# A change to a kernel

A Trainium2 kernel in Tile. Each change is traced through the code before it is run; then its result is given, and at the end why.

## The inputs

From the reference program:

~~~python
D_MODEL = 1024
BATCH = 1
SEQ = 1024
DEPTH = 2
CHUNK = 64
N_EVEN = (DEPTH + 1) // 2
N_ODD = DEPTH // 2
EPS = 1e-6
S5_WIDTH = D_MODEL
S5_GROUP = 16
S5_GROUPS = S5_WIDTH // S5_GROUP
S5_STATE = 64
RET_HEADS = 8
RET_DK = D_MODEL // (2 * RET_HEADS)
RET_DV = D_MODEL // RET_HEADS
RET_QK = RET_HEADS * RET_DK
RET_WIDTH = RET_HEADS * RET_DV
ROPE_BASE = 10000.0
AB_IN = 2 * S5_WIDTH + 2 * RET_QK + 2 * RET_WIDTH
AB_MIX = S5_WIDTH + RET_WIDTH
CONV_WIDTH = D_MODEL
CONV_K = 31
C_IN = 3 * CONV_WIDTH
kernel_name = 'hybrid_s5_retention_conformer_conv'
_drawn_inputs = setup_inputs
def setup_inputs(seed: int = 0) -> dict:
    key = jax.random.key(seed)
    ks = jax.random.split(key, 24)
    f32 = jnp.float32
    nrm = lambda k, shape, s: jax.random.normal(k, shape, f32) * s
    G, N, H = S5_GROUPS, S5_STATE, S5_GROUP
    a_re = -0.5 + nrm(ks[4], (N_EVEN, G, N), 0.01)
    a_im = math.pi * jnp.arange(N, dtype=f32)[None, None, :] + nrm(ks[5], (N_EVEN, G, N), 0.01)
    log_dt = jax.random.uniform(ks[6], (N_EVEN, G), f32, math.log(1e-3), math.log(1e-1))
    return {
        'x': nrm(ks[0], (BATCH, SEQ, D_MODEL), 1.0),
        'norm_g': 1.0 + nrm(ks[1], (DEPTH, D_MODEL), 0.01),
        'final_g': 1.0 + nrm(ks[2], (D_MODEL,), 0.01),
        'w_in_ab': nrm(ks[3], (N_EVEN, D_MODEL, AB_IN), D_MODEL ** -0.5),
        's5_a_re': a_re,
        's5_a_im': a_im,
        's5_log_dt': log_dt,
        's5_b_re': nrm(ks[7], (N_EVEN, G, N, H), (2.0 * H) ** -0.5),
        's5_b_im': nrm(ks[8], (N_EVEN, G, N, H), (2.0 * H) ** -0.5),
        's5_c_re': nrm(ks[9], (N_EVEN, G, H, N), (2.0 * N) ** -0.5),
        's5_c_im': nrm(ks[10], (N_EVEN, G, H, N), (2.0 * N) ** -0.5),
        's5_d': nrm(ks[11], (N_EVEN, S5_WIDTH), 1.0),
        's5_glu_w': nrm(ks[12], (N_EVEN, S5_WIDTH, S5_WIDTH), S5_WIDTH ** -0.5),
        's5_glu_b': nrm(ks[13], (N_EVEN, S5_WIDTH), 0.01),
        'w_out_ab': nrm(ks[14], (N_EVEN, AB_MIX, D_MODEL), AB_MIX ** -0.5),
        'w_in_c': nrm(ks[15], (N_ODD, D_MODEL, C_IN), D_MODEL ** -0.5),
        'conv_w': nrm(ks[16], (N_ODD, CONV_K, CONV_WIDTH), CONV_K ** -0.5),
        'conv_b': nrm(ks[17], (N_ODD, CONV_WIDTH), 0.01),
        'conv_ln_g': 1.0 + nrm(ks[18], (N_ODD, CONV_WIDTH), 0.01),
        'conv_ln_b': nrm(ks[19], (N_ODD, CONV_WIDTH), 0.01),
        'w_out_c': nrm(ks[20], (N_ODD, CONV_WIDTH, D_MODEL), CONV_WIDTH ** -0.5),
    }
def setup_inputs(seed=0):
    import zlib
    import numpy as np
    out = dict(_drawn_inputs(seed))
    spreads = {}
    factors = {'norm_g': 5.542,
     'final_g': 30.85,
     's5_a_re': 64.0,
     's5_a_im': 50.504,
     's5_log_dt': 51.168,
     's5_b_re': 64.0,
     's5_b_im': 64.0,
     's5_c_re': 64.0,
     's5_c_im': 64.0,
     's5_glu_b': 8.0,
     'conv_b': 8.0,
     'conv_ln_g': 49.534,
     'conv_ln_b': 47.93}
    for name, (base, spread) in spreads.items():
        noise = np.random.default_rng([zlib.crc32(name.encode()), seed]).standard_normal(out[name].shape)
        drawn = base * np.exp(spread * noise) if base else spread * noise
        out[name] = __import__('jax').numpy.asarray(drawn.astype(out[name].dtype))
    for name, factor in factors.items():
        out[name] = (out[name] * factor).astype(out[name].dtype)
    return out
~~~

## The kernel

This version passes the check below. Parts that the changes do not touch are left out, as marked.

~~~python
import math
from contextlib import ExitStack, nullcontext, contextmanager
from itertools import chain
import numpy as np
import concourse.bass as bass
import concourse.tile as tile
from concourse import mybir
from concourse.masks import make_identity
F32 = mybir.dt.float32
F32R = mybir.dt.float32r
I32 = mybir.dt.int32
AF = mybir.ActivationFunctionType
# ... lines 13 to 15 left out
P = 128
D = 1024
T = 1024
KB = 8
HALF = 512
NH = 8
EPS = 1e-6
CONV_K = 31
MAGIC = 12582912.0
N0, HOLD = 5, 1
# ... lines 26 to 33 stand in the diff
V_NG0, V_NG1, V_FG, V_GLUB, V_CB, V_LNG, V_LNB = range(7)
class Halves:
    def __init__(self, tiles):
        self.tiles = [t[:].rearrange("p (k n) -> p k n", k=KB // 2) for t in tiles]
    def __getitem__(self, i):
        p, kb, n = i
        return self.tiles[kb // (KB // 2)][p, kb % (KB // 2), n]
class Trunk:
    TAPS = (5, 5)
    def __init__(self, ctx, tc, A, out, dbg=None):
        self.ctx, self.tc, self.nc, self.A, self.out = ctx, tc, tc.nc, A, out
        self.dbg = dbg or {}
    def pool(self, name, bufs=1, space=None, stack=None, side=None):
        kw = {"space": space} if space is not None else {}
        if side is not None:
            kw["side"] = side
        if space is not DRAM:
# ... lines 51 to 54 left out
        return p.tile([P, HALF], F32, name=name, tag="aux" if aux else "mm")
    def vec(self, which, kb):
        return self.vecs[:, which * KB + kb: which * KB + kb + 1]
    def plan(self):
        A = self.A
# ... lines 60 to 66 stand in the diff
        seq += [((gate(i, 0), gate(i, 1)), f"{c}{i}") for i in range(8) for c in ("Sa", "Sb")]
        seq += [((gate(i, 0), gate(i, 1)), f"{c}{i}") for i in SWEEP2 for c in ("Sc", "Sd")]
        seq += [(A["w_glu"][nb], f"glu{nb}") for nb in range(8)]
        def wo(h):
            return [q for nb in range(8) for q in ((A["w_out"][nb], f"wos{nb}_{h}"),
                                                   (A["w_out"][8 + nb], f"wor{nb}_{h}"))]
        def ab(h):
            return [q for nb in range(8) for q in ((A["w_c"][8 + nb], f"cb{nb}_{h}"),
                                                   (A["w_c"][nb], f"ca{nb}_{h}"))]
        def cg(h, nbs):
            return [(A["w_c"][16 + nb], f"cg{nb}_{h}") for nb in nbs]
        seq += wo(0) + wo(1)[:4] + ab(0) + wo(1)[4:] + cg(0, range(G0)) + ab(1) + cg(0, range(G0, 8))
        seq += cg(1, range(G0))
        seq += [(A["w_out_c"][nb], f"woc{nb}_{h}") for h in range(2) for nb in range(8)]
        self.wseq, self.wissued, self.wgot = seq, {}, 0
        self.low_load, self.early_low = {}, None
        self.wnames, self.lo_d = {n for _, n in seq}, {}
        self.last_part = self.gp = None
    def wnext(self, name, ahead=2):
        assert self.wseq[self.wgot][1] == name, (self.wseq[self.wgot][1], name)
        for i in range(self.wgot, min(self.wgot + ahead + 1, len(self.wseq))):
            if i not in self.wissued:
                self.wissued[i] = self.wload(*self.wseq[i])
        self.wgot += 1
        return self.wissued.pop(self.wgot - 1)
# ... lines 92 to 95 left out
    def wload(self, src, name):
# ... lines 97 to 108 left out
    def wload_again(self, src, name, low):
        nc = self.nc
        wf = self.wp.tile([P, D], F32, name=f"wf_{name}", tag="wf", bufs=3)
        wh = self.wp.tile([P, KB, P], F32R, name=f"wh_{name}", tag="wh", bufs=3)
# ... lines 113 to 116 left out
            tiles = [self.op_tile(self.opA, "A1", f"wl{i}_{name}") for i in range(2)]
# ... lines 118 to 120 left out
        wl = self.wp.tile([P, KB, P], F32R, name=f"wl_{name}", tag="wl", bufs=3)
# ... lines 122 to 124 left out
    def wload_sums(self, src, name):
        nc = self.nc
        v, fl, A, B = nc.vector, "p k n -> p (k n)", slice(0, HALF), slice(HALF, D)
# ... lines 128 to 151 left out
        wh = self.wp.tile([P, KB, P], F32R, name=f"wh_{name}", tag="wh", bufs=3)
        wl = self.wp.tile([P, KB, P], F32R, name=f"wl_{name}", tag="wl", bufs=3)
# ... lines 154 to 158 left out
    def product(self, ps, w, half, x, start):
        wh, wl = w
# ... lines 161 to 166 left out
    def wload_pieces(self, src, name, pieces, lo):
        nc = self.nc
        wf = self.wp.tile([P, D], F32, name=f"wf_{name}", tag="wf", bufs=3)
        wh = self.wp.tile([P, KB, P], F32R, name=f"wh_{name}", tag="wh", bufs=3)
        wl = self.wp.tile([P, KB, P], F32R, name=f"wl_{name}", tag="wl", bufs=3)
# ... lines 172 to 180 left out
    def mm3(self, ps, w, kb, x, start, stop):
        nc = self.nc
        wh, wl = w
        xh, xl = x
        nc.tensor.matmul(ps, wh[:, kb, :], xh, start=start, stop=False)
        nc.tensor.matmul(ps, wh[:, kb, :], xl, start=False, stop=False)
        self.last_mm = nc.tensor.matmul(ps, wl[:, kb, :], xh, start=False, stop=stop)
    def gemm(self, ps, w, xs, hold=None):
        seq = [(w, xs, kb) for kb in range(KB)]
        self.gemm_seq(ps, seq, hold)
    def gemm_seq(self, ps, seq, hold=None):
        with ExitStack() as held:
            for i, (w, xs, kb) in enumerate(seq):
                if hold and i in hold:
                    held.enter_context(self.tc.issue_after(hold[i].ins))
                self.mm3(ps, w, kb, (xs[kb][0][:], xs[kb][1][:]), i == 0, i == len(seq) - 1)
    def op_tile(self, pool, tag, name):
        return pool.tile([P, HALF], F32R, name=name, tag=tag)
    def run(self):
        tc, nc, A = self.tc, self.nc, self.A
        self.ps_mm = self.pool("ps_mm", 3, PSUM)
        self.cp = self.pool("cp")
        self.wp = self.pool("wp")
        self.opA = self.pool("opA", 16)
        self.dram = self.pool("dram", 1, DRAM)
        self.ident = self.cp.tile([P, P], F32, name="ident")
        make_identity(nc, self.ident)
        self.ones = self.cp.tile([P, P], F32, name="ones")
        nc.vector.memset(self.ones[:], 1.0)
        self.ones_r = self.cp.tile([P, P], F32R, name="ones_r")
# ... lines 211 to 218 stand in the diff
        self.u_d = dt("u_d", [8, 8, 16, 8, P])
        self.y_d = dt("y_d", [8, 8, 16, 8, P])
        self.k_d = dt("k_d", [8, 112 + P, P])
        self.gs_d = dt("gs_d", [D, T])
        self.gr_d = dt("gr_d", [D, T])
        self.yn_d = dt("yn_d", [D, T])
        self.yr_d = dt("yr_d", [D, T])
# ... lines 226 to 232 stand in the diff
            with ExitStack() as st:
                self.layer0_front(st)
            with ExitStack() as st:
                self.retention(st)
        with ExitStack() as st:
            self.layer0_back_and_layer1(st)
    def layer0_front(self, st):
        tc, nc, A = self.tc, self.nc, self.A
# ... lines 241 to 244 left out
        xs = [[None] * KB for _ in range(2)]
        self.plan()
        ssum = ev.tile([P, T], F32, name="ssum")
        self.vecs = self.cp.tile([P, 7 * KB], F32, name="vecs")
        xt = {}
        def squares(kb):
# ... lines 251 to 254 left out
            sq = ev.tile([P, T], F32, name=f"sq_{kb}", tag="sq", bufs=2)
# ... lines 256 to 260 left out
        for _ in range(WARM):
            nc.tensor.matmul(idle[:, :P], self.ones[:], self.ones[:], start=True, stop=True)
        acc = [self.bank(f"ss{h}") for h in range(2)]
        for kb in range(KB):
# ... lines 265 to 272 left out
            for h in range(2):
# ... lines 274 to 284 left out
                xl_ins = nc.vector.scalar_tensor_tensor(xl[:], t[:, c], g, xh[:].bitcast(F32),
                                                        op0=ALU.mult, op1=ALU.subtract)
                xs[h][kb] = (xh, xl)
            if kb == KB - 2:
                split = xl_ins
# ... lines 290 to 292 left out
        self.xs = xs
# ... lines 294 to 309 left out
        for h in range(2):
            rp = acc[h]
# ... lines 312 to 315 left out
        def scaled(nb, w, name, cb):
            for h in range(2):
                ps = self.bank(f"mm_{name}_{h}", aux=False)
                self.gemm(ps[:], w, xs[h], {2: r_mm[h]} if nb == 2 else None)
                cb(h, ps)
        self.u_evac = {}
        def u_block(nb):
# ... lines 323 to 331 left out
            else:
                scaled(nb, self.wnext(f"u{nb}"), f"u{nb}", evac)
            nc.sync.dma_start(self.u_d[nb].rearrange("j h g m -> (h g) j m"), ut[:])
        def keys_queries(p):
            w, t = {}, {}
            for nm in "kq":
                w[nm] = self.wnext(f"{nm}{p}")
                t[nm] = uv.tile([P, T], F32, name=f"{nm}raw_{p}", tag="ut", bufs=2)
            for h in range(2):
                c = slice(h * HALF, (h + 1) * HALF)
                for nm in "kq":
                    ps = self.bank(f"mm_{nm}{p}_{h}", aux=False)
                    self.gemm(ps[:], w[nm], xs[h])
                    nc.vector.tensor_tensor(t[nm][:, c], ps[:], self.R[:, c], op=ALU.mult)
                yield
            for nm in "kq":
                nc.sync.dma_start(self.kq_d[nm][p * P:(p + 1) * P], t[nm][:])
        def values(s):
# ... lines 350 to 356 stand in the diff
                        kb = 2 * j + k
                        xh, xl = xs[h][kb]
                        nc.tensor.matmul(pss[b][:], xh[:, o], wh[:, k, :], start=kb == 0, stop=False)
                        nc.tensor.matmul(pss[b][:], xh[:, o], wl[:, k, :], start=False, stop=False)
                        nc.tensor.matmul(pss[b][:], xl[:, o], wh[:, k, :], start=False, stop=kb == KB - 1)
# ... lines 362 to 372 left out
        for nb in range(3):
# ... lines 374 to 384 left out
        for nb in range(5, 8):
# ... lines 386 to 388 left out
        xp = self.pool("xprep", 1, stack=st)
        sums = self.operand_sums(xp)
        for B in range(8):
            self.s5_states(B)
# ... lines 393 to 399 stand in the diff
            for _ in unit:
                pass
            for _ in range(2 * (B > 0)):
# ... lines 403 to 425 stand in the diff
            nc.sync.dma_start(t[:], self.A["xT"][kb, :, c])
            v.scalar_tensor_tensor(t[:], t[:], self.vec(V_NG0, kb), self.R[:, c], op0=ALU.mult, op1=ALU.mult)
            return t
        for i in range(KB // 2):
            a0, a1 = load(i, 0), load(i, 1)
            t1 = xp.tile([P, HALF], F32, name=f"xt1_{i}", tag="f", bufs=5)
            v.tensor_tensor(t1[:], a1[:], a0[:], op=ALU.subtract)
            keep(t1, "t1", i)
            yield
            keep(a0, "a0", i)
            b1 = load(i + KB // 2, 1)
            keep(b1, "b1", i)
            yield
            v.tensor_tensor(a1[:], b1[:], a1[:], op=ALU.subtract)
            keep(a1, "t3", i)
            b0 = load(i + KB // 2, 0)
            keep(b0, "b0", i)
            yield
            v.tensor_tensor(a0[:], a1[:], a0[:], op=ALU.add)
            keep(a0, "t2", i)
# ... lines 446 to 460 stand in the diff
        return dst[k * P:(k + 1) * P]
    def gates_first(self, gp, i):
        nc, v, X = self.nc, self.nc.vector, self.X
        wa = self.wnext(f"Sa{i}")
        x = self.bank(f"mm_g{i}x", aux=False)
        self.product(x, wa, 0, X["a0"], True)
        s1 = gp.tile([P, HALF], F32, name=f"gp1_{i}", tag="p1", bufs=1)
        nc.scalar.copy(s1[:], x[:])
        wb = self.wnext(f"Sb{i}", ahead=1)
        z = self.bank(f"mm_g{i}z", aux=False)
        self.product(z, wb, 1, X["t2"], True)
        def part(q):
# ... lines 473 to 476 left out
            else:
                self.parts[i].append(t)
        part(0)
        self.wahead(2)
        self.product(x, wa, 1, X["b0"], False)
        t = gp.tile([P, HALF], F32, name=f"gc11_{i}", tag="gc", bufs=3)
        nc.scalar.copy(t[:], x[:])
        nc.sync.dma_start(self.gate_rows(i, 0)[:, :HALF], t[:])
        self.product(z, wb, 0, X["t1"], False)
# ... lines 486 to 492 left out
    def gates_second(self, gp, i):
        nc, v, X = self.nc, self.nc.vector, self.X
# ... lines 495 to 514 left out
    def square_sum(self, pool, t, nb, h, key, accs):
# ... lines 516 to 527 left out
        else:
            accs[(key, h)].append(sq[:])
    def chained(self, made, last=None):
        for ins in made:
            if last is not None:
# ... lines 533 to 541 left out
            yield
            self.tc.cur_priority = old
        return cm()
    def token_sums(self, terms):
        terms = [(ps[:, b * 64:(b + 1) * 64], a[:, b * P:(b + 1) * P]) for ps, a in terms
# ... lines 547 to 561 stand in the diff
        self.last_diag = self.nc.vector.tensor_tensor(
            dg, self.ident[:].unsqueeze(1).broadcast_to([P, nb, P]), r4.unsqueeze(2).broadcast_to([P, nb, P]), op=ALU.mult)
        self.last_spread = self.nc.tensor.matmul(ps, self.ones[:], dg.rearrange("p b t -> p (b t)"), start=True, stop=True)
    def rstd(self, parts, pool, name, idle=0):
        nc = self.nc
        n = parts[0].shape[1]
        nb = n // P
# ... lines 569 to 575 left out
        r4 = pool.tile([P, 4], F32, name=f"{name}_r4", tag="r4", bufs=2)[:, :nb]
        self.rsqrt(r4, ps[:, 0:64 * nb].rearrange("p (b x) -> p b x", x=64)[:, :, 0], 1.0 / D)
        rp = self.bank(f"{name}_R")
        with self.tc.issue_after(self.last_idle.ins) if idle else nullcontext():
            self.spread(rp[:, :n], r4, pool, name)
        return rp
    def s5_params(self, sp, tp):
        nc, A = self.nc, self.A
        v = nc.vector
        n_ = [0]
        NP = 32
        def t(shape=(NP,), dt=F32, keep=None):
            n_[0] += 1
            if keep:
                return sp.tile([P, *shape], dt, name=keep)
            return tp.tile([P, *shape], dt, name=f"s5t{n_[0]}", tag=f"s5t_{'x'.join(map(str, shape))}_{dt}",
                           bufs=4 if shape[0] in (3, 4, 8) else 8)
# ... lines 593 to 600 left out
        def load(name, shape, pool=sp):
# ... lines 602 to 653 left out
        q4 = t((2, NP))
# ... lines 655 to 684 left out
        def cmul(orr, oi, ar, ai, brr, bii, shape, eng=v):
            t1, t2, t3, t4 = t(shape), t(shape), t(shape), t(shape)
# ... lines 687 to 728 left out
        with self.tc.issue_after(self.last_phase.ins):
# ... lines 730 to 732 left out
            den, t2 = t(), t()
# ... lines 734 to 753 left out
        gp = nc.gpsimd
# ... lines 755 to 762 left out
    def outer(self, B, o_r, o_i, ar, ai, br, bi, view, op_r=ALU.subtract, op_i=ALU.add):
        gp = self.nc.gpsimd
        for o, op, (a0, b0), (a1, b1) in ((o_r, op_r, (ar, br), (ai, bi)), (o_i, op_i, (ar, bi), (ai, br))):
# ... lines 766 to 771 left out
        gp, v = nc.gpsimd, nc.vector
# ... lines 773 to 791 left out
    def s5_states(self, B):
        nc, w = self.nc, self.s5
        gp, v = nc.gpsimd, nc.vector
# ... lines 795 to 818 left out
        t2, t4 = (fl(self.big(f"m{i}_{B}", "tmpV", 4)) for i in range(2))
        v.tensor_tensor(t2, vi, ts, op=ALU.mult)
        v.tensor_tensor(t4, vr, ts, op=ALU.mult)
        v.tensor_tensor(vr, vr, tc, op=ALU.mult)
        v.tensor_tensor(vi, vi, tc, op=ALU.mult)
        v.tensor_tensor(vr, vr, t2, op=ALU.add)
        v.tensor_tensor(vi, vi, t4, op=ALU.subtract)
# ... lines 826 to 831 left out
        t2, t3 = (self.big(f"d{i}_{B}", "tmpV", 4) for i in range(2))
        v.tensor_tensor(c0(t2), c0(zi), c0(Ts), op=ALU.mult)
        v.tensor_tensor(c0(t3), c0(zr), c0(Ts), op=ALU.mult)
# ... lines 835 to 858 left out
    def s5_out(self, B):
# ... lines 860 to 876 left out
        for g2 in range(2):
            nc.scalar.copy(yb[:].rearrange("p (q g) m -> p q g m", g=2)[:, :, g2, :],
                           ps[g2][:].rearrange("p (q m) -> p q m", q=4))
        nc.sync.dma_start(self.y_d[B].rearrange("i h g m -> (i h) g m"), yb[:])
    def y_pass(self, rp, cb):
        nc = self.nc
        yt = rp.tile([P, 8, P], F32, name=f"yp_{cb}", tag="yp", bufs=1)
        nc.sync.dma_start(yt[:], self.y_d[cb].rearrange("i h g m -> (h g) i m"))
        yn = rp.tile([P, P, 8], F32, name=f"yn_{cb}", tag="ynt", bufs=1)
        nc.scalar.activation(yn[:], yt[:].rearrange("p i m -> p m i"), AF.Gelu_apprx_tanh)
        nc.sync.dma_start(self.yn_d[cb * P:(cb + 1) * P], yn[:].rearrange("p m i -> p (m i)"))
    def retention(self, st):
        nc, A = self.nc, self.A
        rp = self.rp = self.pool("ret", 1, stack=st)
        early = ExitStack()
        rq = self.rq = self.pool("retq", 1, stack=early, side="right")
        gp = self.gp = self.pool("gates", 1, stack=st)
# ... lines 894 to 897 left out
            f()
        self.rk = rq.tile([P, 2, T], F32, name="ropek")
        nc.sync.dma_start(self.rk[:], A["rope_k"])
        self.mask = rp.tile([P, NH, P], F32, name="retmask")
# ... lines 902 to 912 stand in the diff
            K, Q, qadds = self.ret_rotate(pair)
            V = self.ret_values(pair)
            for f in chunks[pair]:
                f()
            with ExitStack() as held:
                if pair:
                    held.enter_context(self.tc.issue_after(self.last_rs.ins))
                for cb in (2 * pair, 2 * pair + 1):
                    self.y_pass(rq, cb)
            def turned():
                if pair == 3:
                    early.close()
                    self.lp = self.pool("l1", side="right")
            self.ret_heads(pair, K, Q, qadds, V, turned)
        for f in chunks[4]:
# ... lines 928 to 935 stand in the diff
            raw = self.rq.tile([P, T], F32, name=f"{nm}raw_{pair}", tag="raw", bufs=2)
            nc.sync.dma_start(raw[:], src)
            swp = self.rq.tile([P, T], F32, name=f"{nm}swp_{pair}", tag="swp", bufs=2)
            o = rp.tile([P, T], F32, name=f"{nm}rot_{pair}", tag=f"{nm}rot", bufs=1)
            for b in range(4):
                s = b ^ 1
                nc.sync.dma_start(swp[32 * b:32 * b + 32, :], src[32 * s:32 * s + 32, :])
            for c in cs:
                nc.gpsimd.tensor_tensor(raw[:, c], raw[:, c], tab[:, 0, c], op=ALU.mult)
            for c in cs:
# ... lines 946 to 952 stand in the diff
    def ret_values(self, pair):
        vt = self.rp.tile([P, 8, 256], F32, name=f"v_{pair}", tag="v", bufs=1)
        self.nc.sync.dma_start(vt[:], self.v_d[:, pair * 256:(pair + 1) * 256].rearrange("(b p) n -> p b n", b=8))
        return lambda p, b, hh: vt[:, b, hh * P:(hh + 1) * P]
    def ret_heads(self, pair, K, Q, qadds, V, turned):
        nc, rp = self.nc, self.rp
        v = nc.vector
        kt = rp.tile([P, 8, P], F32, name=f"kt_{pair}", tag="kt", bufs=1)
        for hf in range(2):
            ps = self.bank(f"ktp{hf}_{pair}")
# ... lines 963 to 965 left out
            kd = self.kdec[:, 2 * pair:2 * pair + 2, :].rearrange("p h d -> p (h d)")
            self.last_kt = v.tensor_tensor(kt[:, 4 * hf:4 * hf + 4, :], ps[:].rearrange("p (b d) -> p b d", b=4),
                                           kd.unsqueeze(1).broadcast_to([P, 4, P]), op=ALU.mult)
        with self.tc.issue_after(self.last_kt.ins):
            for add in qadds:
                add()
        turned()
        S = rp.tile([P, 8, P], F32, name=f"S_{pair}", tag="S", bufs=1)
        for hf in range(2):
            ps = self.bank(f"kv{hf}_{pair}")
            for b4 in range(4):
# ... lines 977 to 979 left out
                for hh in range(2):
                    r = slice(64 * hh, 64 * hh + 64)
                    nc.tensor.matmul(ps[r, b4 * P:(b4 + 1) * P], kt[:, b, r], V(pair, b, hh),
# ... lines 983 to 995 left out
        for hf in range(2):
# ... lines 997 to 1002 left out
            for hh in range(2):
                self.masked[hf] = v.tensor_tensor(
                    sc[hh][:, 4 * hf:4 * hf + 4, :], sps[hh][:].rearrange("p (b i) -> p b i", b=4),
                    self.mask[:, 2 * pair + hh, :].unsqueeze(1).broadcast_to([P, 4, P]), op=ALU.mult)
        gts = []
        for hh in range(2):
            h = 2 * pair + hh
            gts.append(rp.tile([P, T], F32, name=f"grl_{h}", tag="grl", bufs=2))
        todo = []
        for hf in range(2):
            pss = [self.bank(f"ro{hf}_{2 * pair + hh}") for hh in range(2)]
            def products():
# ... lines 1015 to 1021 left out
                for hh in range(2):
                    for b4 in range(4):
                        b = 4 * hf + b4
                        yield nc.tensor.matmul(pss[hh][:, b4 * P:(b4 + 1) * P], sc[hh][:, b, :],
                                               V(pair, b, hh), start=False, stop=b4 == 3)
            last_ro = self.chained(products())
            ons = []
            for hh in range(2):
                h, ps = 2 * pair + hh, pss[hh]
                st6 = rp.tile([P, 4, 6], F32, name=f"st_{h}_{hf}", tag="bst", bufs=2)
                mv = rp.tile([P, 4, 2], F32, name=f"mv_{h}_{hf}", tag="bmv", bufs=2)
                for b4 in range(4):
# ... lines 1034 to 1040 stand in the diff
                                                   rs[:, b4:b4 + 1], op0=ALU.subtract, op1=ALU.mult)
                ons.append(on)
            todo.append(ons)
            for hb in ((), (0, 1))[hf]:
                for hh in (1, 0):
                    tp = self.bank(f"rt{hb}_{2 * pair + hh}")
# ... lines 1047 to 1049 left out
                    nc.scalar.copy(gts[hh][:, c], tp[:])
        for hh in range(2):
            h = 2 * pair + hh
            nc.sync.dma_start(self.yr_d[h * P:(h + 1) * P], gts[hh][:])
    def split(self, src, hi, lo, eng, behind=None):
        self.nc.scalar.copy(hi[:], src)
        with self.tc.issue_after(behind.ins) if behind else nullcontext():
            eng.tensor_tensor(lo[:], src, hi[:].bitcast(F32), op=ALU.subtract)
    def layer0_back_and_layer1(self, st):
        nc, A = self.nc, self.A
        v, gp = nc.vector, nc.gpsimd
        lp = self.lp
# ... lines 1062 to 1066 left out
        def load_split(src, name, halves):
            res = [[], []]
            def put(kb, h, f):
                a, b = (self.op_tile(self.opA, f"A{h}", f"{name}{q}{kb}_{h}") for q in "hl")
                self.split(f, a, b, v, None if halves or h == 0 else self.last_kt if kb < 6 else self.masked[0])
                res[h].append((a, b))
            for h in range(2):
                for kb in range(KB):
                    if halves:
                        f = lp.tile([P, HALF], F32, name=f"{name}f{kb}_{h}", tag="tp", bufs=3)[:]
                        with self.tc.issue_after(ygs[5 + 6 * h].ins):
                            nc.sync.dma_start(f, src[rows(kb), hs(h)])
                        g = lp.tile([P, HALF], F32, name=f"{name}g{kb}_{h}", tag=("cs", "pilot", "cq", "sq")[kb % 4], bufs=1)[:]
# ... lines 1080 to 1083 left out
                    else:
                        f = lp.tile([P, HALF], F32, name=f"{name}f{kb}_{h}", tag="u", bufs=5)[:]
                        nc.sync.dma_start(f, src[rows(kb), hs(h)])
                    put(kb, h, f)
            return res
        hgb = self.cp.tile([P, KB], F32, name="hgb")
        v.tensor_scalar(hgb[:], self.vecs[:, V_GLUB * KB:(V_GLUB + 1) * KB], 0.5, None, op0=ALU.mult)
        ys_in = load_split(self.yn_d, "y", False)
        ys = [[None] * KB for _ in range(2)]
        ws, ygs = {}, []
        order = [(n, h) for h in range(2) for n in range(2)]
        order += [(n, h) for n in range(2, 6) for h in range(2)] + [(6, 0), (7, 0), (6, 1), (7, 1)]
# ... lines 1096 to 1102 stand in the diff
            nc.scalar.activation(yg[:], yg[:], AF.Silu)
# ... lines 1104 to 1110 stand in the diff
            nc.scalar.mul(a[:], sg[:], 0.5)
            glu_end = v.scalar_tensor_tensor(b[:], sg[:], 0.5, a[:].bitcast(F32), op0=ALU.mult, op1=ALU.subtract)
            ys[h][nb] = (a, b)
        yr = load_split(self.yr_d, "yr", True)
        hx = [None, None]
        accs = {}
        def w_out(h, nbs):
            for nb in nbs:
                xt = lp.tile([P, HALF], F32, name=f"xr{nb}_{h}", tag="ld", bufs=2)
                nc.sync.dma_start(xt[:], A["xT"][nb, :, hs(h)])
                ws = self.wnext(f"wos{nb}_{h}")
                wr = self.wnext(f"wor{nb}_{h}")
                ps = self.bank(f"mm_wo{nb}_{h}", aux=False)
                seq = [(ws, ys[h], kb) for kb in range(KB)] + [(wr, yr[h], kb) for kb in range(KB)]
                if nb == 0:
                    seq.append(seq.pop(KB - 1))
                self.gemm_seq(ps[:], seq, self.hold if h and nb == 0 else None)
                t = lp.tile([P, HALF], F32, name=f"x1_{nb}_{h}", tag="ev", bufs=3)
                v.tensor_tensor(t[:], ps[:], xt[:], op=ALU.add)
                nc.sync.dma_start(self.x1_d[rows(nb), hs(h)], t[:])
                self.square_sum(lp, t, nb, h, "s1", accs)
        def h1(h):
            rp = self.rstd(accs[("s1", h)], lp, f"r1_{h}")
            res = []
            for kb in range(KB):
                t = (opB.tile([P, HALF], F32, name=f"x1n{kb}_{h}", tag="B1") if h else
                     lp.tile([P, HALF], F32, name=f"x1n{kb}_{h}", **({"tag": "u", "bufs": 5} if kb < 5 else
# ... lines 1138 to 1141 left out
                a, b = (self.op_tile(self.opA, f"A{h}", f"h1{q}{kb}_{h}") for q in "hl")
# ... lines 1143 to 1150 left out
        def ab(h):
            for nb in range(8):
# ... lines 1153 to 1155 left out
                sg = lp.tile([P, HALF], F32, name=f"sb{nb}_{h}", tag="ev", bufs=3)
# ... lines 1157 to 1169 left out
        def gates(halves, nbs, hold={}):
            for nb in nbs:
                wg = self.wnext(f"cg{nb}_{halves[0]}")
                for h in halves:
                    pg = self.bank(f"mm_g{nb}_{h}", aux=False)
                    self.gemm(pg[:], wg, hx[h], hold.get(nb) if len(halves) == 1 else None)
                    sg = lp.tile([P, HALF], F32, name=f"sgg{nb}_{h}", tag="ev", bufs=3)
# ... lines 1177 to 1186 left out
        def conv(h, n2):
            accs_, outs, us, s0s = [], [], [], []
            late = h == 0 and n2 == 0
            for nb in (n2, n2 + 1):
                u = ub[h][nb]
                with self.at(105000 + 100000 * h + 100 * nb):
                    s0 = lp.tile([P, HALF], F32, name=f"tp{nb}_{h}_0", tag="tp", bufs=3)
                    nc.scalar.activation(s0[:], u[:, 0:HALF], AF.Identity, scale=cw[:, nb, 0:1],
                                         bias=self.vec(V_CB, nb))
# ... lines 1196 to 1206 left out
                outs.append(opB.tile([P, HALF], F32, name=f"co{nb}_{h}", tag="B0"))
            for k in range(NT[h], CONV_K):
                for i, nb in enumerate((n2, n2 + 1)):
                    dst = outs[i] if k == CONV_K - 1 else accs_[i]
# ... lines 1211 to 1231 left out
        def csquare(h, nb):
            sq = (self.opA.tile([P, HALF], F32, name=f"cvq{nb}_{h}", tag="A1") if h else
                  lp.tile([P, HALF], F32, name=f"cvq{nb}_{h}", tag="sq", bufs=1))
            nc.scalar.activation(sq[:], cv[h][nb][:], AF.Square)
            return sq
        def conv_center(h):
            acc = lp.tile([P, HALF], F32, name=f"cq_{h}", tag="cq", bufs=1)
            for nb in range(4):
                c = cv[h][nb]
                gp.tensor_tensor(c[:], c[:], pilot[h][:], op=ALU.subtract)
# ... lines 1242 to 1245 left out
            sm = lp.tile([P, HALF], F32, name=f"cs2_{h}", tag="cs", bufs=1)
# ... lines 1247 to 1256 left out
        def conv_norm(h):
# ... lines 1258 to 1260 left out
            s1, s2 = st[:, 0:256], st[:, 256:512]
            if h == 0:
                gp.tensor_tensor(sm[:], sm[:], cv[h][7][:], op=ALU.add)
                gp.tensor_tensor(acc[:], acc[:], q7[:], op=ALU.add)
                self.token_sums([(s1, sm[:]), (s2, acc[:])])
# ... lines 1266 to 1273 stand in the diff
            self.rsqrt(r4, v4)
            v.tensor_tensor(d4, d4, r4, op=ALU.mult)
            Rp = ps_cv.tile([P, HALF], F32, name=f"cR_{h}", tag="cn")
            self.spread(Rp[:], r4, lp, f"cR_{h}")
            Dp = ps_cv.tile([P, HALF], F32, name=f"cD_{h}", tag="cn")
            self.spread(Dp[:], d4, lp, f"cD_{h}", *(("tp", 3) if h else ("dg", 1)))
            self.norm_mm[h] = self.last_stat, self.last_spread
            R = lp.tile([P, HALF], F32, name=f"RL_{h}", tag="cq", bufs=1)
            dl = lp.tile([P, HALF], F32, name=f"dl_{h}", tag="cs", bufs=1)
            for nb in range(8):
                c = cv[h][nb]
                e1, e = (v, gp) if h == 0 else (gp, gp) if nb in (3, 5, 7) else (v, v)
                z = ps_cv.tile([P, HALF], F32, name=f"zz{nb}_{h}", tag="cv") if e is v else c
                e1.tensor_tensor(z[:], c[:], (R if e1 is gp else Rp)[:], op=ALU.mult)
                if nb == 0:
                    nc.scalar.copy(R[:], Rp[:])
                    nc.scalar.copy(dl[:], Dp[:])
                e.tensor_tensor(z[:], z[:], dl[:], op=ALU.subtract)
                nc.scalar.activation(z[:], z[:], AF.Silu, scale=self.vec(V_LNG, nb), bias=self.vec(V_LNB, nb))
                g = lp.tile([P, HALF], F32, name=f"gl{nb}_{h}", **({"tag": "tp", "bufs": 3} if h else
                                                                   {"tag": "ld", "bufs": 2}))
# ... lines 1295 to 1297 left out
                pt = (self.opA, "A1") if h and nb == 7 else (opB, f"B{1 - h}")
                a, b = (self.op_tile(*pt, f"z{q}{nb}_{h}") for q in "hl")
                self.split(z[:], a, b, e)
# ... lines 1301 to 1303 left out
        def w_out_c(h, nb, cols, hold=None):
# ... lines 1305 to 1325 left out
        def final_norm(h, c):
# ... lines 1327 to 1329 left out
            rp = self.rstd([final[h][nb][1][:, c] for nb in ((0, KB - 1) if h else (0,))], lp, f"rf_{h}_{c.start}",
# ... lines 1331 to 1414 left out
def _blocks(w):
    n = w.shape[1] // P
    return np.ascontiguousarray(w.reshape(KB, P, n, P).transpose(2, 1, 0, 3))
def _shape_constants():
    f = np.float32
    c = {}
    half = 32
    freqs = (f(10000.0) ** (-np.arange(half, dtype=f) / f(half))).astype(f)
    ang = (np.arange(T, dtype=f)[None, :] * freqs[:, None]).astype(f).astype(np.float64)
    cos, sin = np.cos(ang), np.sin(ang)
    rope = np.stack([np.concatenate([cos, cos] * 2, 0), np.concatenate([-sin, sin] * 2, 0)], 1)
# ... lines 1426 to 1434 stand in the diff
    c["ret_mask"] = m.astype(f)
    c["ret_kdec"] = np.repeat((gam[None, :] ** (127.0 - i)[:, None])[:, :, None], 64, axis=2).astype(f)
    c["ret_g128"] = np.repeat((gam ** 128.0).reshape(4, 2).T, 64, axis=0).astype(f)
    m01 = np.ones((P, P), f)
    m01[:, 0] = 0.0
    c["s5_m01"] = m01
    return {k: np.ascontiguousarray(v) for k, v in c.items()}
def layout(inp):
    inp = {k: np.asarray(v) for k, v in inp.items()}
    f = np.float32
    A = {}
    A["xT"] = inp["x"][0].T.reshape(KB, P, T)
    w = inp["w_in_ab"][0]
    s5p = np.arange(D).reshape(8, 8, 16).transpose(0, 2, 1).reshape(D)
    order = np.concatenate([w[:, 0:1024][:, s5p], w[:, 1024:2048][:, s5p], w[:, 4096:5120], w[:, 2048:3072]],
                           axis=1)
    A["w_ab"] = _blocks(order)
    A["w_v"] = w[:, 3072:4096].reshape(4, 2, P, 2, HALF).transpose(3, 0, 2, 1, 4).reshape(8, P, KB, P)
    A["w_glu"] = _blocks(inp["s5_glu_w"][0][s5p][:, s5p])
    wo = inp["w_out_ab"][0]
    A["w_out"] = np.concatenate([_blocks(wo[:1024][s5p]), _blocks(wo[1024:])], 0)
    A["w_c"] = _blocks(inp["w_in_c"][0])
    A["w_out_c"] = _blocks(inp["w_out_c"][0])
    col = lambda v: v.reshape(KB, P).T
    A["vecs"] = np.concatenate([col(inp["norm_g"][0]), col(inp["norm_g"][1]), col(inp["final_g"]),
                                col(inp["s5_glu_b"][0][s5p]), col(inp["conv_b"][0]), col(inp["conv_ln_g"][0]),
                                col(inp["conv_ln_b"][0])], axis=1)
    A["conv_w"] = inp["conv_w"][0].reshape(CONV_K, KB, P).transpose(2, 1, 0)
    gn = lambda a: a.reshape(32, 2, 64).transpose(1, 2, 0).reshape(P, 32)
    ldt = np.broadcast_to(inp["s5_log_dt"][0][:, None], (64, 64))
# ... lines 1465 to 1482 left out
def body(tc, A, out, dbg=None):
# ... lines 1484 to 1490 left out
    A = {k: nc.dram_tensor(k, v.shape, F32, kind="ExternalInput").ap() for k, v in arrays.items()}
# ... lines 1492 to 1496 left out
~~~

## The check

Each version is built for the chip and then run in the instruction-level simulator with its race detector on. The run must end, and the outputs must be finite and agree with the reference within bounds. A version can fail by a data race, a semaphore race, a deadlock, NaN or inf, wrong values, a read of memory that it has not written, or a refusal by the build. The simulator fills memory that was never written with NaN and refuses most reads of bytes that still belong to an earlier tile. Tile gives a tile its slot at its first write; tiles of one tag take their slots in the order in which the code first writes them, while other ready work may be reordered; a deadlock over slots is found when the kernel is built. The race detector takes semaphore waits and drains, with what follows from them, as order. Queue order serves between TensorE's matmuls and transposes, except in the row-tile case below; on another engine it does not order a compute instruction's write after an earlier compute instruction's read, whatever the distance. It also counts as data races, when nothing orders them, two engines on one PSUM bank and 32-partition quadrant, reads included; two matmuls from different row tiles of one tiling mode into one bank and quadrant; and two Pool instructions in which different Q7 cores both read or both write the same 16 partitions, the cores being counted from each operand's start partition. A wait on an engine's compute instruction covers its earlier compute instructions. Most reads of SBUF or PSUM bytes last written under another tensor's name are refused, padding included.

## Change 1, to the kernel above

~~~diff
--- before.py
+++ after.py
@@ -26,8 +26,8 @@
 WARM = 14
 WAIT = 8
 IDLE = 5
-TWICE = ("wo", "cb", "ca", "cg")
-LO_V = {"u4", "u5", "u6", "v0_", "v1_", "v2_", "v3_", "wos", "wor"}
+TWICE = ("wo", "cb", "ca", "cg", "v0", "v1")
+LO_V = {"u4", "u5", "u6", "v0", "v1", "wos", "wor"}
 G0 = 3
 SWEEP2 = (7, 0, 1, 2, 3, 4, 5, 6)
 UNITS = (("v", 0), ("kq", 0), ("kq", 1), ("v", 2), ("kq", 2), ("kq", 3), ("v", 1), ("v", 3))
@@ -60,7 +60,7 @@
         seq = [(A["w_ab"][nb], f"u{nb}") for nb in range(8)]
         for nm, s in UNITS:
             if nm == "v":
-                seq += [(A["w_v"][4 * (s // 2) + j], f"v{s}_{j}") for j in range(4)]
+                seq += [(A["w_v"][4 * (s // 2) + j], f"v{s // 2}{j}_{s % 2}") for j in range(4)]
             else:
                 seq += [(A["w_ab"][28 + s], f"k{s}"), (A["w_ab"][24 + s], f"q{s}")]
         gate = lambda i, n: A["w_ab"][8 + 2 * i + n]
@@ -211,8 +211,6 @@
         nc.vector.tensor_copy(self.ones_r[:], self.ones[:])
         self.epst = self.cp.tile([P, 1], F32, name="epst")
         nc.vector.memset(self.epst[:], EPS)
-        self.mhalf = self.cp.tile([P, KB], F32, name="mhalf")
-        nc.vector.memset(self.mhalf[:], -0.5)
         self.warm = self.cp.tile([P, 1], F32, name="warm")
         nc.scalar.copy(self.warm[:], self.ones[:, 0:1])
         dt = lambda n, shape: self.dram.tile(shape, F32, name=n)
@@ -226,7 +224,7 @@
         self.x1_d = dt("x1_d", [D, T])
         self.kq_d = {n: dt(f"{n}_d", [HALF, T]) for n in "kq"}
         self.v_d = dt("v_d", [T, D])
-        self.x_d = {n: dt(f"x_{n}_d", [KB // 2, P, 2, HALF]) for n in ("a0", "b0", "b1", "t1", "t2", "t3", "t4")}
+        self.x_d = {n: dt(f"x_{n}_d", [KB // 2, P, HALF]) for n in ("a0", "b0", "b1", "t1", "t2", "t3", "t4")}
         self.part_d = dt("part_d", [8, 2, P, HALF])
         with ExitStack() as mid:
             self.ps_aux = self.pool("ps_aux", 5, PSUM, stack=mid)
@@ -350,7 +348,7 @@
             n, h = s // 2, s % 2
             pss = [self.bank(f"mm_v{s}_{b}", aux=b == 3) for b in range(4)]
             for j in range(4):
-                wh, wl = (t[:].rearrange("p (k a) n -> p k (a n)", a=4) for t in self.wnext(f"v{s}_{j}"))
+                wh, wl = (t[:].rearrange("p (k a) n -> p k (a n)", a=4) for t in self.wnext(f"v{n}{j}_{h}"))
                 for b in range(4):
                     o = slice(b * P, (b + 1) * P)
                     for k in range(2):
@@ -393,7 +391,7 @@
             nm, s = UNITS[B]
             unit = keys_queries(s) if nm == "kq" else values(s)
             next(unit)
-            for _ in range((B > 0) + (B > 3)):
+            for _ in range(B in (2, 3, 4, 5)):
                 next(sums, None)
             if B:
                 self.s5_out(B - 1)
@@ -403,23 +401,18 @@
                 next(sums, None)
             if B < 7:
                 self.s5_tables(B + 1)
-            if B == 5:
+            if B == 6:
                 self.X = {}
-                self.load_set("a0", "A0")
-                self.load_set("t2", "A0")
+                for n in ("a0", "t2"):
+                    self.load_set(n, "A0", xp, "f", 5)
         self.s5_out(7)
-        self.load_set("b0", "A1")
-        self.load_set("t1", "A1")
+        for n in ("b0", "t1"):
+            self.load_set(n, "A1", xp, "f", 5)
     def operand_sums(self, xp):
         nc = self.nc
         v = nc.vector
         def keep(f, name, i):
-            hi = xp.tile([P, HALF], F32R, name=f"{name}h_{i}", tag="hi", bufs=2)
-            lo = xp.tile([P, HALF], F32R, name=f"{name}l_{i}", tag="lo", bufs=1)
-            nc.scalar.copy(hi[:], f[:])
-            v.tensor_tensor(lo[:], f[:], hi[:].bitcast(F32), op=ALU.subtract)
-            for q, t in enumerate((hi, lo)):
-                nc.sync.dma_start(self.x_d[name][i, :, q, :], t[:].bitcast(F32))
+            nc.sync.dma_start(self.x_d[name][i], f[:])
         def load(kb, h):
             c = slice(h * HALF, (h + 1) * HALF)
             t = xp.tile([P, HALF], F32, name=f"xn{kb}_{h}", tag="f", bufs=5)
@@ -446,15 +439,15 @@
             v.tensor_tensor(b0[:], b0[:], a0[:], op=ALU.subtract)
             keep(b0, "t4", i)
             yield
-    def load_set(self, name, tag):
+    def load_set(self, name, tag, pool, ftag, bufs):
+        nc = self.nc
         self.X[name] = []
         for i in range(KB // 2):
-            pair = []
-            for q in range(2):
-                t = self.op_tile(self.opA, tag, f"X{name}{'hl'[q]}_{i}")
-                self.nc.sync.dma_start(t[:].bitcast(F32), self.x_d[name][i, :, q, :])
-                pair.append(t)
-            self.X[name].append(pair)
+            f = pool.tile([P, HALF], F32, name=f"X{name}f_{i}", tag=ftag, bufs=bufs)
+            nc.sync.dma_start(f[:], self.x_d[name][i])
+            hi, lo = (self.op_tile(self.opA, tag, f"X{name}{q}_{i}") for q in "hl")
+            self.split(f[:], hi, lo, nc.vector)
+            self.X[name].append((hi, lo))
     def gate_rows(self, i, n):
         dst = self.gs_d if i < 4 else self.gr_d
         k = (2 * i + n) % 8
@@ -547,15 +540,11 @@
                  for b in range(a.shape[1] // P)]
         for i, (o, a) in enumerate(terms):
             self.last_stat = self.nc.tensor.matmul(o, a, self.ones[:, :64], start=i == 0, stop=i == len(terms) - 1)
-    def rsqrt(self, dst, src, scale=1.0, pool=False):
+    def rsqrt(self, dst, src, scale=1.0, eps=None):
         nc = self.nc
-        if pool:
-            nc.vector.tensor_scalar(dst, src, scale, EPS, op0=ALU.mult, op1=ALU.add)
-            nc.gpsimd.tensor_tensor(dst, dst, self.mhalf[:, :dst.shape[1]], op=ALU.pow)
-        else:
-            root = nc.scalar.activation(dst, src, AF.Sqrt, scale=scale, bias=self.epst[:])
-            nc.vector.reciprocal(dst, dst)
-            return root
+        root = nc.scalar.activation(dst, src, AF.Sqrt, scale=scale, bias=self.epst[:] if eps is None else eps)
+        nc.vector.reciprocal(dst, dst)
+        return root
     def spread(self, ps, r4, pool, name, tag="dg", bufs=1):
         nb = r4.shape[1]
         dg = pool.tile([P, 4, P], F32, name=f"{name}_dg", tag=tag, bufs=bufs)[:, :nb, :]
@@ -902,11 +891,13 @@
         nc.sync.dma_start(self.mask[:], A["ret_mask"])
         self.kdec = rp.tile([P, NH, 64], F32, name="kdec")
         nc.sync.dma_start(self.kdec[:], A["ret_kdec"])
+        self.reps = rp.tile([P, NH], F32, name="reteps")
+        nc.sync.dma_start(self.reps[:], A["ret_eps"])
         self.g128 = rp.tile([P, 4], F32, name="g128")
         nc.sync.dma_start(self.g128[:], A["ret_g128"])
         def sets(*names):
             for name, tag in names:
-                self.load_set(name, tag)
+                self.load_set(name, tag, gp, "xs", 2)
         chunks = [first[2:3], first[3:6],
                   first[6:] + [lambda: self.load_parts(gp, SWEEP2[1]), lambda: sets(("t3", "A0"), ("b1", "A1"), ("t4", "A1"))], second[:4], second[4:]]
         for pair in range(4):
@@ -928,8 +919,6 @@
             f()
     def ret_rotate(self, pair):
         nc, A, rp = self.nc, self.A, self.rp
-        tq = self.rq.tile([P, 2, T], F32, name=f"ropeq_{pair}", tag="ropeq", bufs=1)
-        nc.sync.dma_start(tq[:], A["rope_q"][pair])
         cs = [slice(h * HALF, (h + 1) * HALF) for h in range(2)]
         def turn(nm, tab):
             src = self.kq_d[nm][pair * P:(pair + 1) * P]
@@ -946,7 +935,7 @@
                 nc.vector.tensor_tensor(swp[:, c], swp[:, c], tab[:, 1, c], op=ALU.mult)
             return o, [lambda c=c: nc.vector.tensor_tensor(o[:, c], raw[:, c], swp[:, c], op=ALU.add) for c in cs]
         krot, kadds = turn("k", self.rk)
-        qrot, qadds = turn("q", tq)
+        qrot, qadds = turn("q", self.rk)
         for add in kadds + qadds:
             add()
         return krot, qrot, ()
@@ -1034,7 +1023,7 @@
                     v.bn_stats(st6[:, b4, :], ps[:, b4 * P:(b4 + 1) * P])
                     v.bn_aggr(mv[:, b4, :], st6[:, b4, :])
                 rs = rp.tile([P, 4], F32, name=f"rs_{h}_{hf}", tag="brs", bufs=2)
-                self.last_rs = self.rsqrt(rs[:], mv[:, :, 1])
+                self.last_rs = self.rsqrt(rs[:], mv[:, :, 1], eps=self.reps[:, h:h + 1])
                 on = rp.tile([P, 4, P], F32, name=f"on_{h}_{hf}", tag="on", bufs=3)
                 for b4 in range(4):
                     v.tensor_scalar(on[:, b4, :], ps[:, b4 * P:(b4 + 1) * P], mv[:, b4, 0:1],
@@ -1096,7 +1085,7 @@
         for nb, h in order:
             if h == 0:
                 ws[nb] = self.wnext(f"glu{nb}")
-            yg = lp.tile([P, HALF], F32, name=f"yg{nb}_{h}", tag="ld", bufs=2)
+            yg = lp.tile([P, HALF], F32, name=f"yg{nb}_{h}", tag="u", bufs=5)
             ygs.append(nc.sync.dma_start(yg[:], self.gs_d[rows(nb), hs(h)]))
             yn = lp.tile([P, HALF], F32, name=f"yn{nb}_{h}", tag="ev", bufs=3)
             nc.sync.dma_start(yn[:], self.yn_d[rows(nb), hs(h)])
@@ -1104,7 +1093,7 @@
             gp.tensor_tensor(yg[:], yg[:], yn[:], op=ALU.mult)
             ps = self.bank(f"mm_glu{nb}_{h}", aux=False)
             self.gemm(ps[:], ws[nb], ys_in[h])
-            sg = lp.tile([P, HALF], F32, name=f"sg{nb}_{h}", tag="u", bufs=5)
+            sg = lp.tile([P, HALF], F32, name=f"sg{nb}_{h}", tag="ld", bufs=2)
             nc.scalar.activation(sg[:], ps[:], AF.Tanh, scale=0.5, bias=hgb[:, nb:nb + 1])
             v.scalar_tensor_tensor(sg[:], sg[:], 1.0, yg[:], op0=ALU.add, op1=ALU.mult)
             a, b = (self.op_tile(opB, f"B{h}", f"ys{q}{nb}_{h}") for q in "hl")
@@ -1266,8 +1255,8 @@
             else:
                 self.token_sums([(s1, sm[:]), (s2, acc[:]), (s1, cv[h][7][:]), (s2, q7[:])])
             st4 = st[:].rearrange("p (k b x) -> p k b x", k=2, x=64)
-            t4 = [lp.tile([P, 4], F32, name=f"cn4_{i}_{h}", tag=f"cn4_{i}", bufs=1) for i in range(4)]
-            d4, q4, v4, r4 = (t[:] for t in t4)
+            t4 = lp.tile([P, 4, 4], F32, name=f"cn4_{h}", tag="cn4", bufs=1)
+            d4, q4, v4, r4 = (t4[:, i, :] for i in range(4))
             nc.scalar.activation(q4, st4[:, 0, :, 0], AF.Square, scale=1.0 / D)
             nc.scalar.mul(d4, st4[:, 0, :, 0], 1.0 / D)
             v.scalar_tensor_tensor(v4, st4[:, 1, :, 0], 1.0 / D, q4, op0=ALU.mult, op1=ALU.subtract)
@@ -1426,9 +1415,7 @@
     c["rope_k"] = rope.astype(f)
     gam = 1.0 - 2.0 ** (-5.0 - np.arange(NH, dtype=np.float64))
     i = np.arange(P, dtype=np.float64)
-    qd = 0.125 * gam[:, None] ** ((np.arange(T) % P)[None, :] + 1.0)
-    qdec = np.repeat(qd.reshape(4, 2, 1, T), 64, axis=2).reshape(4, P, 1, T)
-    c["rope_q"] = (rope[None] * qdec).astype(f)
+    c["ret_eps"] = (EPS / (0.125 * gam[None, :] ** (i + 1.0)[:, None]) ** 2).astype(f)
     jj, ii = np.meshgrid(i, i, indexing="ij")
     ok = ~((ii < 64) & (jj >= 64))
     m = np.where(ok[:, None, :], gam[None, :, None] ** (np.abs(ii - jj) - (ii + 1.0))[:, None, :], 0.0)
~~~

### Trace

1. Hunks in order, without judgement.
 - `TWICE`, `LO_V`: prefixes for the value weights.
 - `plan`/`values`: names become `v{s // 2}{j}_{s % 2}`.
 - `run`: `mhalf` goes. `x_d` tiles become `[KB // 2, P, HALF]`.
 - `layer0_front`: `sums` steps redistributed; `load_set` of a0, t2 moves from B 5 to B 6 and stages through xp tag "f".
 - `keep`: one fp32 DMA; tags "hi" and "lo" go. `load_set` loads f and splits it.
 - `rsqrt`: `pool` goes, `eps` comes.
 - Retention: new `reps`; `sets` uses gp tag "xs", bufs 2; `ropeq` goes and q turns with `self.rk`; the statistics take `eps`.
 - GLU: `yg` and `sg` exchange tags "ld" and "u".
 - `conv_norm`: four small tiles become one `[P, 4, 4]`.
 - Constants: `rope_q` out, `ret_eps` in.

2. Weight names. UNITS has v 0, 2, 1, 3. The plan gives `v00_0..v03_0`, `v10_0..v13_0`, `v00_1..v03_1`, `v10_1..v13_1`. For s=2, `values` has n=1, h=0 and asks for `v1{j}_0`; for s=3, `v1{j}_1`. These satisfy the assert in `wnext`. The source index `4 * (s // 2) + j` is unchanged, so both halves really load the same block, and `_0` comes before `_1`, as a saved low part needs.

3. What does `TWICE` do to them? `wload`'s body is left out. `wload_again` has a branch that makes two "A1" tiles, while `values` does `t[:].rearrange(...)`, which a `Halves` object could not serve. At B=6 A1 is also expected to hold xs[1]. The branch's condition is left out. The other path makes `wl` as `[P, KB, P]`, which suits `values`. This stays a residual risk rather than a finding. `LO_V`'s matching is left out too.

4. Are all sums kept before they are loaded? `operand_sums` yields four times per i: after t1, after b1, after b0, after t4. That is 16 in all. The first loop now steps at B = 2, 3, 4, 5, once each; the second steps twice for each B from 1. Totals: B=1: 2; B=2: 5; B=3: 8; B=4: 11; B=5: 14; B=6: 16. The sixteenth `next` runs `keep(a0, "t2", 3)` and `keep(b0, "t4", 3)`, and only then does `if B == 6` call `load_set`. At B=5 the count of 14 would have lacked them, and the load was moved accordingly. At B=7 the default `None` covers exhaustion. The count closes exactly.

5. `keep` hands f to a DMA, and f is later overwritten in place: `keep(a0, "a0", i)` and then `v.tensor_tensor(a0[:], a1[:], a0[:], op=ALU.add)`. Is the write ordered after the DMA's read? Both are accesses to one tile, so Tile records write-after-read and waits on the DMA. The DRAM tile `x_d[name][i]` is `[P, HALF]`, equal to f. `load_set` reads the same tile, a tracked read-after-write.

6. Slots of "f" (5). Per i: a0, a1, t1, b1, b0, five live at most. After the sums come Xa0f_0..3, Xt2f_0..3, then b0 and t1. Each f is freed after the copy and subtract of `split`. Those need A0 slots. A0's xs[0] is last read by kq 3 at B=5; v 1 and v 3 (B 6 and 7) take h = 1, so xs[1]. Hence a0 and t2 (8 + 8 tiles) can take A0's 16 slots at B=6. b0 and t1 take A1 after B=7, whose last reader is v 3. No cycle.

7. `load_set` operands: the ScalarE copy goes from fp32 SBUF to the F32R tile, and the VectorE subtract reads f and `hi` bitcast, both in SBUF on 128 partitions starting at 0. The rounding to hi and the fp32 residual are the ones `keep` used to form. Consumers get a tuple in place of a list; `product` takes `x` as one set, with its pairs in the same hi, lo order.

8. "xs" in gp, 2 slots: order t3, b1, t4. t3 waits for A0 releases from the first sweep, traced earlier in `first[...]`; b1 and t4 wait for A1 likewise. No first-sweep product needs an "xs" tile, so no cycle arises. gp is opened before `sets` is defined.

9. `rsqrt`: printed callers are `rstd` (scale), the retention statistics (`eps=`) and `conv_norm` (two arguments). None passes `pool`. Lines 294 to 309 are left out, and a caller there with `pool=True` would be refused; nothing printed shows one. It still returns `root`, so `self.last_rs.ins` lives.

10. Is the retention result the same? The old q carried qd = 0.125·gam^(i+1), with i = token mod 128. The state term and the score term are both linear in q, so the new output is y/qd. The mask already holds gam^(|i−j|−(i+1)) and is unchanged. The variance becomes var/qd², and `ret_eps` = EPS/qd², so 1/sqrt gives qd·rs, and (y−m)/qd times qd·rs equals the old value.

 Does qd lie along partitions there? `matmul(pss..., sc[hh][:, b, :], V(...))` puts the columns of sc, the i tokens, on output partitions; the mask's columns are i too. `reps[:, h:h+1]` is `[P, 1]` per token and head. For h=0, gam = 0.96875 and i=127 gives qd near 0.0021 and eps near 0.22: finite and ordinary. The Trainium skill's ScalarE page allows a per-partition pointer bias.

11. `ret_eps` shape: `gam[None, :] ** (i + 1.0)[:, None]` is `[128, 8]`, matching `reps`. It is loaded before the pair loop. The dictionary of constants supplies DRAM inputs; `rope_k` is `[P, 2, T]`, indexed `tab[:, 0, c]` as `tq` was. `rk` lies in rq, closed in `turned` at pair 3, after its rotation was traced. Readers of `rk` release before the space is reused.

12. GLU tags. "u" (5) first serves the 16 `f` tiles of `load_split(self.yn_d, "y", False)`, then 16 `yg`, then x1n. An f needs an A slot held by the gates' operands, and those gates need no `yg`. A yg is freed by its own `scalar_tensor_tensor` into `sg`. "ld" (2) serves sg, then xr, then gl, in trace order. sg 2 waits for sg 0's final two operations, which need an opB slot and yg 0, both earlier. yr's DMA behind `ygs[5 + 6 * h]` indexes 5 and 11 of 16; yg 11 needs yg 6 released, which needs GLU product 6 and never yr. No deadlock.

13. `conv_norm`: `t4[:, i, :]` is `[P, 4]` unit-step. q4 and d4 are written by ScalarE, v4 by VectorE, r4 by the Sqrt, each before its read. `spread` finds `r4.shape[1]` = 4. For h=1 the tile waits for h=0's last spread, traced earlier.

14. Space. xp loses 3 × 2 KiB. rq loses 8 KiB of `ropeq`. cp loses `mhalf`. rp gains 32 bytes and gp 4 KiB. The delicate spot is pair 3, when lp replaces rq while gp is still open: there the left side is larger by about 4 KiB and lp saves only bytes. Several tags of gp, rp and lp are left out, so the total cannot be formed. Refusal for space remains possible but unshown.

15. PSUM: no bank, matmul or start flag changes, so no new collision.

16. Weighing. No printed line yields a fault. The riskiest new access is the read of `x_d["t2"][3]` at B=6, closed by the sixteenth `next`, which runs just before it. Remaining doubts are the unseen branch of `wload_again`, the unseen calls of `rsqrt`, and the 4 KiB beside lp. The forecast is a pass.

Verdict before the run: it passes the check (chance of passing: 77 in 100).

### Result

The version passed the check. It also gave the right result on a Trainium2 chip.

## Why change 1 passed

A near version produced NaN or inf:

~~~text
NonfiniteError: x_t2_d_97 has 65536 nan elements, 100%
~~~

From that version to this one:

~~~diff
--- before.py
+++ after.py
@@ -402,5 +402,5 @@
             if B < 7:
                 self.s5_tables(B + 1)
-            if B == 5:
+            if B == 6:
                 self.X = {}
                 for n in ("a0", "t2"):
~~~

The weakest place is the read of the kept operand sums. `operand_sums` yields four times for each of four i, and the sixteenth `next` is the one that runs `keep(a0, "t2", 3)`. The rule is in the code: `load_set` of "t2" must come after that step.

The change slows the stepping. `range(B in (2, 3, 4, 5))` gives one step at each of those B, and `range(2 * (B > 0))` gives two from B = 1. Through B = 5 that is 4 + 10 = 14; at B = 6 the two further steps make 16, and only then does `if B == 6:` reach its loads.

The near version kept `if B == 5:`. After 14 steps `a0` is complete, since the fourteenth runs `keep(a0, "a0", 3)`, but the fourth piece of `t2` is two steps away. `x_d["t2"][3]` is `[P, HALF]`, 128 × 512 = 65536 elements, which is exactly the message's count, all NaN, in `x_t2_d_97`.

The kernel before the change could load at B = 5 because `(B > 0) + (B > 3)` gave 7 steps there, and 7 + 10 = 17 exceeds 16.

The trace in hindsight. The forecast was right. Step 4 decided it: its totals 2, 5, 8, 11, 14, 16 recount correctly, and it says that 14 at B = 5 "would have lacked them", which the near version's NaN confirms for `t2`. Step 10's figures also recount: 0.125·0.96875^128 is about 0.0021, and EPS over its square about 0.22.

Steps 3, 9 and 14 leaned on left-out lines: the branch in `wload_again`, other callers of `rsqrt`, and the pool totals. Step 7's use of the pairs by `product` and step 11's input dictionary did so in part. The pass settles these for this build: nothing was refused, the values agree, and the chip gave the right result.

To carry over. When a change alters how often a generator of stores is stepped between other work, count its yields against the steps taken before the first load of its results. Check the last piece of each set separately, since one set may be complete while another is not.
